# A change to a kernel

A Trainium2 kernel in raw Bass. Each change is traced through the code before it is run; then its result is given, and at the end why.

## The inputs

From the reference program:

~~~python
D_MODEL = 2048
BATCH = 1
SEQ = 256
DEPTH = 1
DEC_BATCH = 8
DEC_SEQ = 8
PAST_LEN = 2048
PAGE_SIZE = 128
LRU_WIDTH = D_MODEL // 2
LRU_BLOCKS = 16
LRU_BLOCK = LRU_WIDTH // LRU_BLOCKS
LRU_C = 8.0
CONV_WIDTH = 4
DN_HEAD_DIM = 128
DN_HEADS = (D_MODEL // 2) // DN_HEAD_DIM
DN_DK = DN_HEAD_DIM
DN_DV = DN_HEAD_DIM
DN_QK = DN_HEADS * DN_DK
DN_VW = DN_HEADS * DN_DV
DN_CHUNK = 64
POOL_WIDTH = D_MODEL // 2
POOL_WINDOWS = (2, 4, 8, 16)
POOL_GROUPS = 4
POOL_GROUP = POOL_WIDTH // POOL_GROUPS
POOL_BUF = 15
D_FF = 4 * D_MODEL
EPS = 1e-6
IN_SPLITS = (LRU_WIDTH, LRU_WIDTH, DN_QK, DN_QK, DN_VW, DN_VW, DN_HEADS, DN_HEADS, POOL_WIDTH, D_MODEL, D_MODEL, D_MODEL)
D_IN = sum(IN_SPLITS)
kernel_name = 'hybrid_rglru_deltanet_pool_step'
~~~

The reference program's inputs, by name, type and shape:

~~~text
x_prompt: float32 [1, 256, 2048]
x_sample: float32 [8, 8, 2048]
state_lru_h: float32 [1, 8, 1024]
state_lru_conv: float32 [1, 8, 3, 1024]
state_dn_s: float32 [1, 8, 8, 128, 128]
state_dn_conv: float32 [1, 8, 3, 3072]
state_pool: float32 [1, 8, 15, 1024]
norm_mix: float32 [1, 2048]
w_in: float32 [1, 2048, 13328]
lru_conv_w: float32 [1, 4, 1024]
lru_conv_b: float32 [1, 1024]
lru_gate_a_w: float32 [1, 16, 64, 64]
lru_gate_a_b: float32 [1, 1024]
lru_gate_x_w: float32 [1, 16, 64, 64]
lru_gate_x_b: float32 [1, 1024]
lru_lambda: float32 [1, 1024]
dn_conv_w: float32 [1, 4, 3072]
dn_a_log: float32 [1, 8]
dn_dt_bias: float32 [1, 8]
dn_norm_w: float32 [1, 128]
pool_w: float32 [1, 4, 256, 256]
pool_scale: float32 [1, 1024]
w_br_lru: float32 [1, 1024, 2048]
w_br_dn: float32 [1, 1024, 2048]
w_br_pool: float32 [1, 1024, 2048]
w_out: float32 [1, 2048, 2048]
norm_mlp: float32 [1, 2048]
w_up: float32 [1, 2048, 8192]
w_down: float32 [1, 8192, 2048]
norm_final: float32 [2048]
~~~

## The kernel

This version passes the check below. Parts that the changes do not touch are left out, as marked.

~~~python
from contextlib import ExitStack
import numpy as np
import concourse.bass as bass
from concourse import mybir
ALU = mybir.AluOpType
ACT = mybir.ActivationFunctionType
F32 = mybir.dt.float32
F32R = mybir.dt.float32r
P = 128
D = 2048
NP, DB, DT = 256, 8, 8
NS = DB * DT
N = NP + NS
# ... lines 14 to 19 left out
GROUPS, GW_ = 4, 256
# ... lines 21 to 27 left out
CB, SMALL_LEVELS = 32, 4
C_MIX, C_MLP, C_FIN, C_CW = 0, KD, 2 * KD, 3 * KD
# ... lines 30 to 34 left out
RING, BANKS = 6, 4
TILE = 4 * 256
# ... lines 37 to 46 left out
class Chain:
    def __init__(self, eng, sem):
        self.eng, self.sem, self.n, self.loop = eng, sem, 0, None
    def link(self, ins):
        ins.then_inc(self.sem, 1)
        self.n += 1
        if self.loop is None:
            self.eng.wait_ge(self.sem, self.n)
        else:
            it, start, first, per = self.loop
            self.eng.wait_ge(self.sem, it * per + (self.n - first * per))
# ... lines 58 to 64 left out
def cols(t, index, width, lo=0, n=None, rows=P):
    n = width if n is None else n
    if isinstance(index, int):
        return t[0:rows, index * width + lo:index * width + lo + n]
    return t[0:rows, bass.ds(index * width + lo, n)]
def build(nc, A):
    with ExitStack() as ctx:
        place = [(nc.sbuf_base + 31) // 32 * 32]
        def sb(name, n, dt=F32):
            t = nc.alloc_sbuf_tensor_at(name, [P, n], dt, offset=place[0])
            place[0] += (4 * n + 31) // 32 * 32
            return t
        at_raw = place[0]
        RAW, HI = sb("raw", RING * TILE), sb("hi", RING * TILE, F32R)
        LO = nc.alloc_sbuf_tensor_at("lo", [P, RING * TILE], F32R, offset=at_raw)
# ... lines 80 to 83 left out
        QKV = sb("qkv", 24 * N)
# ... lines 85 to 91 left out
        PRM = sb("params", NPAR)
        R = sb("rms_scale", N)
        GS = sb("gate", 2 * N)
        RN, BG = sb("qk_scale_rows", N), sb("beta_gamma_rows", N)
        BR = sb("head_rows", 4 * N)
        ROWS = nc.dram_tensor("row_scratch", (4 * HEADS, N), F32, kind="Internal").ap()
# ... lines 98 to 105 stand in the diff
        BM = sb("batch_mask", DB)
        LH0, LHO = sb("lru_h0", KW * DB), sb("lru_h_out", KW * (DB + 1))
        NSP = sb("lru_rate", KW)
        RC = sb("pool_recip", GROUPS * 16)
        F16 = sb("pool_first", 32)
        SMALL = sb("small", 4)
# ... lines 112 to 114 left out
        def scr(lo, n, rows=P):
            return SCR[0:rows, lo:lo + n]
# ... lines 117 to 120 left out
        FM = QKV[:, 18 * N:18 * N + 6 * P]
# ... lines 122 to 124 left out
        BQ, BK, BB, BG_ = (BR[:, i * N:(i + 1) * N] for i in range(4))
        WX = scr(2 * N, 4 * P, NS)
        VT, XX, YY = scr(2 * N, N), scr(3 * N, N), scr(4 * N, N)
        o = 5 * N + 64
        XT, KT, QT, KB, EG, KG1, QG1, WQS, DTM, LT, QKD = (
            scr(o, N), scr(o + N, N), scr(o + 2 * N, N), scr(o + 3 * N, N), scr(o + 4 * N, N),
            scr(o + 5 * N, P), scr(o + 5 * N + P, P), scr(o + 5 * N + 2 * P, 32 * DB), scr(o + 7 * N, N), scr(o + 8 * N, N), scr(o + 9 * N, N))
        o += 10 * N
        VB, KDC = scr(o, 3 * P), scr(o + 6 * P, 3 * P)
# ... lines 134 to 140 stand in the diff
        DD = scr(2730, 2 * N)
        PW = scr(3370, GROUPS * 2 * GW_)
        PI, PO = scr(5418, KW * DB * PB), scr(6378, KW * (DB + 1) * PB)
        ZT, O1 = scr(0, 2 * N), scr(2 * N, 2 * N)
        RO = scr(4 * N, N, 16)
        OSQ = scr(7 * N, 8 * N)
        ZB = scr(7 * N, 8 * N)
# ... lines 148 to 155 left out
        AX = [ctx.enter_context(nc.psum_tensor(f"aux{i}", [P, 512], F32)) for i in range(4)]
        def sem(name):
            return ctx.enter_context(nc.semaphore(name))
        raw_full = [sem(f"raw_full{i}") for i in range(RING)]
        hi_ready = sem("hi_ready")
        lo_ready, tile_used, evacuated = sem("lo_ready"), sem("tile_used"), sem("evacuated")
        (const_loaded, conv_in_loaded, ones_ready, masks_ready, xhi_ready, xlo_ready, sq_used, var_ready, sqrt_ready) = map(sem, (
            "const_loaded", "conv_in_loaded", "ones_ready", "masks_ready", "xhi_ready", "xlo_ready", "sq_used", "var_ready",
            "sqrt_ready"))
        x_loaded = [sem(f"x_loaded{i}") for i in range(8)]
        sqx_ready, sqx_pool, sqx_sum = sem("x_squares"), sem("x_squares_pool"), sem("x_squares_sum")
        prefix_ready, tail_copied, conv_ready, th_ready, qkv_ready = map(sem, (
            "prefix_ready", "tail_copied", "conv_ready", "th_ready", "qkv_ready"))
        (row_a, row_b, row_c, row_d, row_e, row_f, row_g, row_psum, row_cols, row_beg, qk_sq) = map(sem, (
            "row_abs", "row_exp", "row_one_plus", "row_ln", "row_decay", "row_decay_exp", "row_gamma", "row_psum",
            "row_cols", "row_exp_cols", "qk_sq"))
        (gw_loaded, gates_psum, gate_tanh, la_ready, a_ready, m_ready, root_ready, h_ready, lho_copied,
         gsq_ready, gin_ready, gth_ready) = map(sem, (
            "gw_loaded", "gates_psum", "gate_tanh", "log_a_ready", "a_ready", "one_minus_a2", "root_ready",
            "h_ready", "lho_copied", "gelu_sq", "gelu_in", "gelu_tanh"))
        of_ready, ohi_ready, o_ready = sem("of_ready"), sem("ohi_ready"), sem("o_ready")
        gate_ready, merged_ready, mhi_ready, mlo_ready = map(sem, (
# ... lines 178 to 188 stand in the diff
        osq_ready, o_ss_psum, ro_ready, zr_tanh = map(sem, ("o_sq", "o_ss_psum", "o_scale_rows", "z_tanh"))
        x2_loaded, sq2_ready, sq2_used, sq2_sum, xh2_ready, xg2_ready = map(sem, (
            "residual_loaded", "sq2_ready", "sq2_used", "sq2_sum", "xh2_ready", "xg2_ready"))
        hf_ready, hm_ready, out_ready = map(sem, ("relu2_hi", "relu2_lo", "out_ready"))
        (last_half, last_squared, last_summed, last_sums, tok_var, tok_root, tok_rms, rms_spread, gained) = map(sem, (
            "last_half", "last_squared", "last_summed", "last_sums", "token_var", "token_root", "token_rms",
            "rms_spread", "gained"))
        h0_loaded = sem("lru_h0_loaded")
        first_rms, first_spread, ident_ready = sem("first_rms"), sem("first_spread"), sem("ident_ready")
        out_stored, y_stored = sem("out_stored"), sem("y_stored")
        dve_step, act_step, pool_step = sem("dve_step"), sem("act_step"), sem("pool_step")
        block = ctx.enter_context(nc.Block())
        @block.sync
        def _(sp):
# ... lines 203 to 205 left out
            def load(n0, per, it, j, w, row, col):
# ... lines 207 to 210 left out
                rows = w[row:row + 512] if isinstance(row, int) else w[bass.ds(row, 512)]
# ... lines 212 to 275 left out
        def _(pool):
            ch = Chain(pool, pool_step)
            pool.memset(ones[:], 1.0).then_inc(ones_ready, 1)
            def select(t, pattern, base, mult, op=ALU.is_ge, fill=0.0):
                ch.link(pool.affine_select(out=t, in_=t, compare_op=op, fill=fill, base=base,
                                           pattern=pattern, channel_multiplier=mult))
            pool.memset(EONE[:], 0.0)
            pool.memset(PAD[0][:, 0:CW - 1], 0.0)
# ... lines 284 to 291 stand in the diff
            pool.memset(SMALL[:, 0:2], 1.0)
            for g in range(GROUPS):
                pool.memset(RC[:, 16 * g:16 * (g + 1)], 1.0 / (2 << g))
            ch.link(pool.memset(F16[:], 0.0))
# ... lines 296 to 302 left out
            select(ident[:], [[-1, P]], 0, 1, ALU.not_equal, 1.0)
            pool.sem_inc(ident_ready, 1)
            select(SMALL[:, 1:2], [[0, 1]], -HEADS, 1)
            for c in range(2):
                select(MASKI[:, c * P:(c + 1) * P], [[1, P]], 0, -1)
            select(MASKI[:, NP:N], [[1, NS]], 0, -1)
            select(MASKI[:, NP:N], [[-DT, DB], [0, DT]], 0, 1)
# ... lines 310 to 323 stand in the diff
                if i == 5:
                    ins.then_inc(sqx_pool, 1)
                else:
                    ch.link(ins)
            def prefix(ct):
                for m in range(2):
                    ins = pool.tensor_copy(
                        PAD[m][:, NP + 3:347].rearrange("p (b t) -> p b t", b=DB)[:, :, 0:CW - 1],
                        cols(CI, ct, 24, 24 * m, 24).rearrange("p (b t) -> p b t", b=DB))
                ins.then_inc(prefix_ready, 1)
# ... lines 334 to 356 stand in the diff
            ch.link(pool.tensor_tensor(BM[0:NS, 0:4], BM[0:NS, 0:4], BM[0:NS, 4:8], ALU.add))
            pool.sem_inc(masks_ready, 1)
            pool.wait_ge(masks_ready, 1)
            def history(strip, strips_done, ct, evac):
                if strips_done is not None:
                    pool.wait_ge(conv_ready, strips_done)
                    pool.wait_ge(tail_copied, strips_done)
                    prefix(ct)
                pool.wait_ge(evacuated, evac)
                for m in range(2):
                    pool.tensor_copy(cols(CO, ct, 27, 27 * m, 3), PAD[m][:, NP:NP + 3])
                    ins = pool.tensor_copy(
                        cols(CO, ct, 27, 27 * m + 3, 24).rearrange("p (b t) -> p b t", b=DB),
# ... lines 370 to 376 stand in the diff
                if it == 3:
                    return
                pool.wait_ge(h_ready, it + 1)
                for m in range(2):
                    pool.tensor_copy(cols(LHO, it, 18, 9 * m, 1), TR[:, m * N + NP - 1:m * N + NP])
                    ins = pool.tensor_copy(cols(LHO, it, 18, 9 * m + 1, 8),
                                           TR[:, m * N + NP + DT - 1:(m + 1) * N:DT])
                ins.then_inc(lho_copied, 1)
            def gate_weights(it):
                pool.wait_ge(gates_psum, it)
                pool.dma_start(GWT, cols(A["gates"], it, 4 * P)).then_inc(gw_loaded, 16)
# ... lines 388 to 391 left out
            pool.wait_ge(tail_copied, 16)
            pool.dma_start(A["conv_out"], CO).then_inc(out_stored, 16)
            def head_rows_in(h):
                src = bass.AP(ROWS.tensor, ROWS.offset + h * N, [[0, P], [HEADS * N, 4], [1, N]])
# ... lines 396 to 402 stand in the diff
                    .then_inc(ss_loaded, 16)
                pool.wait_ge(khat_ready, h + 1)
                pool.wait_ge(vt_ready, h + 1)
                pool.tensor_tensor(KG1, KB[:, P:2 * P], EG[:, P:2 * P], ALU.mult)
                pool.tensor_tensor(samples_of(WQS, 0), samples_of(KB[:, NP:N], 0), samples_of(EG[:, NP:N], 0), ALU.mult)
                pool.tensor_tensor(QG1, QT[:, P:2 * P], EG[:, P:2 * P], ALU.mult)
                pool.tensor_tensor(samples_of(WQS, DT), samples_of(QT[:, NP:N], 0), samples_of(EG[:, NP:N], 0),
# ... lines 410 to 425 stand in the diff
                ch.link(pool.memset(U12[NS:P, P:2 * P], 0.0))
            def clear_decay():
                ch.link(pool.memset(DTM, 0.0))
                pool.sem_inc(decay_cleared, 1)
            def half(h0):
                ch.link(pool.memset(WQS, 0.0))
# ... lines 432 to 453 left out
            for g in range(GROUPS):
# ... lines 455 to 463 left out
                pool.wait_ge(evacuated, POOL_T + 2 * g + 2 + BANKS)
# ... lines 465 to 480 left out
            for i, (lo, hi) in enumerate(((0, 2), (2, HEADS))):
                src = bass.AP(ZROWS.tensor, ZROWS.offset + lo * N, [[0, P], [1, (hi - lo) * N]])
                pool.dma_start(ZB[:, lo * N:hi * N], src).then_inc(zb_loaded[i], 16)
# ... lines 484 to 542 left out
        def _(act):
            ch = Chain(act, act_step)
# ... lines 545 to 559 left out
            def gained_x(pair):
                act.wait_ge(x_loaded[pair], 16)
                for k in (2 * pair, 2 * pair + 1):
                    act.activation(XH[:, k * N:(k + 1) * N], MG[:, k * N:(k + 1) * N], ACT.Copy,
                                   scale=PRM[:, C_MIX + k:C_MIX + k + 1]).then_inc(xhi_ready, 1)
# ... lines 565 to 579 left out
            def row_scalars(part):
# ... lines 581 to 602 left out
                act.activation(SMALL[:, 3:4], PRM[:, C_ALOG:C_ALOG + 1], ACT.Exp).then_inc(row_b, 1)
# ... lines 604 to 625 left out
            def lru_step(it, k):
# ... lines 627 to 639 left out
                elif k == 2:
                    act.wait_ge(m_ready, it + 1)
                    act.activation(TR, TH, ACT.Sqrt, scale=-1.0).then_inc(root_ready, 1)
                elif k == 3:
                    act.wait_ge(evacuated, it * 4 + (LRU_T + 4 + BANKS))
                    act.activation(GQ[it], GL, ACT.Square).then_inc(gsq_ready, 1)
                elif k == 4:
                    act.wait_ge(gin_ready, it + 1)
                    act.activation(GQ[it], GQ[it], ACT.Tanh, scale=0.7978845608028654).then_inc(gth_ready, 1)
                elif k == 5:
                    act.wait_ge(of_ready, it + 1)
                    act.activation(cols(OH, it, 2 * N), GL, ACT.Copy).then_inc(ohi_ready, 1)
# ... lines 652 to 657 left out
            def gate(it, s, t0, g0):
                act.wait_ge(evacuated, it * 8 + (t0 + 4 * s + 2 + BANKS))
                act.activation(GS[:], GS[:], ACT.Tanh, scale=0.5).then_inc(gate_ready, 1)
# ... lines 661 to 667 stand in the diff
                elif k == 1:
                    act.wait_ge(tok_psum, h + 1)
                    for c, n in enumerate((P, P, NS)):
                        act.activation(VB[0:n, c * P:(c + 1) * P], AX[2][0:n, c * P:(c + 1) * P], ACT.Copy,
                                       scale=cols(COL, h, 1, c * 56 + 16, 1, n))
                    for c, n in enumerate((P, P, NS)):
                        ins = act.activation(KDC[0:n, c * P:(c + 1) * P], AX[3][0:n, c * P:(c + 1) * P], ACT.Copy,
                                             scale=cols(COL, h, 1, c * 56 + 40, 1, n))
                    ins.then_inc(tok_scaled, 1)
                elif k == 15:
                    act.wait_ge(uw_psum, h + 1)
                    act.activation(W0, AX[0][:, 0:P], ACT.Copy).then_inc(w0_ready, 1)
# ... lines 680 to 682 left out
                elif k == 18:
                    act.wait_ge(u1_psum, h + 1)
                    act.activation(U12[:, 0:P], AX[2][:, P:2 * P], ACT.Copy).then_inc(u1_ready, 1)
            def gated(it, n0, t0, h0, after):
                if it == 0:
                    own = {8: [lambda: gate(0, 0, t0, 0)], 9: [lambda: dn_step(h0, 0)], 11: [lambda: dn_step(h0, 1)]}
                else:
                    own = joined({8: [lambda: gate(it, 0, t0, 0)]}, dn_steps(dn_step, it + h0, False))
# ... lines 691 to 708 left out
            def o_squares():
                act.wait_ge(dn_done, HEADS)
                act.activation(OSQ, QKV[:, V0:V0 + 8 * N], ACT.Square).then_inc(osq_ready, 1)
            def z_gate(s):
                act.wait_ge(evacuated, Z_T + 2 * s + 2 + BANKS)
                act.activation(ZT, GS[:], ACT.Tanh, scale=0.5).then_inc(zr_tanh, 1)
# ... lines 715 to 732 left out
            def residual(s):
# ... lines 734 to 737 left out
                for m in range(2):
                    ins = act.activation(cols(XH, s, 2 * N, m * N, N), cols(X2, s, 2 * N, m * N, N), ACT.Copy,
                                         scale=cols(PRM, s, 2, C_MLP + m, 1))
# ... lines 741 to 755 left out
            def last_squares(d):
# ... lines 757 to 759 left out
                if d < 6:
                    for c in (2 * d, 2 * d + 1):
                        ins = act.activation(MG[:, c * N:(c + 1) * N], X2[:, c * N:(c + 1) * N], ACT.Copy,
                                             scale=PRM[:, C_FIN + c:C_FIN + c + 1])
# ... lines 764 to 779 left out
        def _(dve):
            ch = Chain(dve, dve_step)
# ... lines 782 to 784 left out
            def tt(out, a, b, op):
                return dve.tensor_tensor(out, a, b, op)
            def ts(out, a, s1, op0, s2=None, op1=None):
                return dve.tensor_scalar(out, a, s1, s2, op0, op1) if op1 is not None else \
                    dve.tensor_scalar(out, a, s1, None, op0)
# ... lines 790 to 990 left out
            def lru_step(it, k):
# ... lines 992 to 1034 left out
                else:
                    dve.wait_ge(ohi_ready, it + 1)
                    tt(cols(OL, it, 2 * N), GL, cols(OH, it, 2 * N).bitcast(F32), ALU.subtract).then_inc(o_ready, 1)
# ... lines 1038 to 1049 left out
            def gate(n0, t0, it, s):
                tile_done(n0, 12, it, 6 * s + 3)
                dve.wait_ge(evacuated, it * 8 + (t0 + 4 * s + BANKS))
                for m in range(2):
                    tt(GS[:, m * N:(m + 1) * N], MB[m][:, 0:N], R[:], ALU.mult).then_inc(evacuated, 1)
            def merge(n0, t0, g0, it, s, branch):
# ... lines 1056 to 1063 left out
                dve.wait_ge(evacuated, it * 8 + (t0 + 4 * s + 4 + BANKS))
# ... lines 1065 to 1068 left out
                    return
                ins.then_inc(merged_ready, 1)
                dve.wait_ge(mhi_ready, it * 2 + (s + 1))
                stt(cols(ML, it, 4 * N, 2 * s * N, 2 * N), sums, 0.5,
# ... lines 1073 to 1092 stand in the diff
                    if h % 4 == 0:
                        dve.wait_ge(decay_cleared, h // 4 + 1)
# ... lines 1095 to 1100 stand in the diff
                    tt(KB, KT, BB, ALU.mult).then_inc(khat_ready, 1)
# ... lines 1102 to 1168 stand in the diff
                elif k == 16:
                    dve.wait_ge(s1_psum, h + 1)
                    tt(VB[0:NS, 2 * P:3 * P], VB[0:NS, 2 * P:3 * P], AX[1][0:NS, 2 * P:3 * P], ALU.subtract) \
                        .then_inc(r2_ready, 1)
                elif k == 17:
                    dve.wait_ge(w1_psum, h + 1)
                    tt(VB[:, P:2 * P], VB[:, P:2 * P], AX[1][:, P:2 * P], ALU.subtract).then_inc(r1_ready, 1)
                    link(dve.tensor_copy(U12[0:NS, P:2 * P], AX[0][0:NS, 2 * P:3 * P]))
                    tt(WX.rearrange("p (b v) -> p b v", b=4), U12[0:NS, None, P:2 * P].to_broadcast([NS, 4, P]),
                       BM[0:NS, 0:4, None].to_broadcast([NS, 4, P]), ALU.mult).then_inc(w_ready, 1)
                elif k == 19:
                    dve.wait_ge(fin_psum, h + 1)
# ... lines 1181 to 1187 left out
                    ins.then_inc(dn_done, 1)
            def gated(it, n0, t0, g0, h0, branch, after):
                gate0, merge0 = lambda: gate(n0, t0, it, 0), lambda: merge(n0, t0, g0, it, 0, branch)
                dn = [lambda k=k: dn_step(h0, k) for k in range(20)]
                own = {8: [gate0], 10: [merge0]}
                if h0 is not None and it == 0:
                    own = {8: [gate0, dn[0]], 10: [dn[1]], 11: [dn[3], merge0, dn[4]], 12: [dn[5], dn[6]]}
                elif h0 is not None:
                    own = joined(own, dn_steps(dn_step, it + h0, False))
# ... lines 1197 to 1213 left out
            def pool_sums(g):
                w = 2 << g
                tile_done(POOL_N, 16, 0, 4 * g + 3)
                if g == 0:
                    dve.wait_ge(ss_stored, 4 * 32)
# ... lines 1219 to 1223 left out
                dve.wait_ge(evacuated, POOL_T + 2 * g + 2 + BANKS)
                dve.wait_ge(pfx_ready, g + 1)
                src = ups
                for i in range(g + 1):
                    dst = (SA, SB_)[i % 2].rearrange("p (m c) -> p m c", m=2)
                    lo, s = (2 << i) - 1, 1 << i
# ... lines 1230 to 1328 left out
            def mlp(it, after):
                own = {8 + 4 * s: [lambda s=s: relu2(it, s)] for s in range(4)}
# ... lines 1331 to 1367 left out
        def _(pe):
# ... lines 1369 to 1373 left out
            def tile(n0, per, t0, tper, it, j, t, kb, blocks, xh, xl, wait=None, between=(), half=None):
# ... lines 1375 to 1378 left out
                for m in range(2):
                    if kb == 0:
                        pe.wait_ge(evacuated, it * tper + (t0 + t + m + 1))
                    for k in range(4):
                        at = slot * TILE + k * 256 + m * P
# ... lines 1384 to 1395 left out
            def first_tile(j):
                g, s = j // 2, j % 2
                def part(weights, acts, first, last):
                    for k in range(4 * g, 4 * g + 4):
# ... lines 1400 to 1403 left out
                        for m in range(2):
                            at = j % RING * TILE + k % 4 * 256 + m * P
# ... lines 1406 to 1430 left out
            def beta_a(j):
                slot = (BA_N + j) % RING
                pe.wait_ge(lo_ready, BA_N + j + 1 + RING)
                for k in range(8 * j, 8 * j + 8):
                    at, g = slot * TILE + k % 8 * P, 32 * (k % 4)
# ... lines 1436 to 1447 left out
            def strip(n0, per, t0, tper, it, j, t, xh, xl, waits=None, tiles=4, between=None):
                for i in range(tiles):
                    tile(n0, per, t0, tper, it, j + i, t, 4 * i, 4 * tiles, xh, xl,
                         None if waits is None else waits(i), (between or {}).get(j + i, ()))
# ... lines 1452 to 1484 left out
                ins.then_inc(gates_psum, 1)
            def lru(it, between):
                strip(LRU_N, 8, LRU_T, 4, it, 0, 0, XH, XL, between=between)
                strip(LRU_N, 8, LRU_T, 4, it, 4, 2, XH, XL, between=between)
# ... lines 1489 to 1499 stand in the diff
                if k == 1:
                    if first:
# ... lines 1502 to 1510 stand in the diff
                        pe.transpose(AX[2][:, c * P:(c + 1) * P], wide_v[:, c * P:(c + 1) * P], ident[:])
                        ins = pe.transpose(AX[3][:, c * P:(c + 1) * P], wide_k[:, c * P:(c + 1) * P], ident[:])
                    ins.then_inc(tok_psum, 1)
                elif k < 15 and k % 2:
# ... lines 1515 to 1537 stand in the diff
                    pe.wait_ge(qg_ready, h + 1)
                    pe.wait_ge(ss_loaded, h * 16 + 16)
                    mm(AX[0][:, 0:P], XT[:, 0:P], VB[:, 0:P])
# ... lines 1541 to 1547 left out
                elif k == 16:
# ... lines 1549 to 1552 left out
                    mm(AX[3][:, 0:P], W0, QKD[:, 0:P]).then_inc(s1_psum, 1)
                elif k == 17:
                    pe.wait_ge(s1_ready, h + 1)
                    pe.wait_ge(r2_ready, h + 1)
                    mm(AX[1][:, P:2 * P], KG1, S1)
                    mm(AX[0][:, 2 * P:3 * P], wide_x[:, 2 * P:3 * P], VB[:, 2 * P:3 * P]).then_inc(w1_psum, 1)
                elif k == 18:
                    pe.wait_ge(r1_ready, h + 1)
                    mm(AX[2][:, P:2 * P], XT[:, P:2 * P], VB[:, P:2 * P]).then_inc(u1_psum, 1)
                elif k == 19:
                    pe.wait_ge(w_ready, h + 1)
                    pe.wait_ge(u1_ready, h + 1)
# ... lines 1565 to 1572 left out
                    ins.then_inc(fin_psum, 1)
            def gated(it, n0, t0, h0, first, o0, between=None):
# ... lines 1575 to 1582 left out
                for s in range(2):
                    strip(n0, 12, t0, 8, it, 6 * s, 4 * s, XH, XL, between=between)
                    strip(n0, 12, t0, 8, it, 6 * s + 4, 4 * s + 2, OH, OL,
                          waits=(lambda i: (o_ready, o0 + 2 * (i + 1))) if first is not None and s == 0 else None,
# ... lines 1587 to 1590 left out
            def pool_product(g):
# ... lines 1592 to 1597 left out
                for m in range(2):
                    for k in range(2):
                        at = (2 * g + k) * GW_ + m * P
# ... lines 1601 to 1662 left out
def kernel(x_prompt, x_sample, state_lru_h, state_lru_conv, state_dn_s, state_dn_conv, state_pool,
# ... lines 1664 to 1699 left out
    rows = lambda k, n: r["out_" + k].reshape(P, -1, n).transpose(2, 1, 0).reshape(n, -1)
# ... lines 1701 to 1708 left out
~~~

## The check

Each version is built for the chip and then run in the instruction-level simulator with its race detector on. The run must end, and the outputs must be finite and agree with the reference within bounds. A version can fail by a data race, a semaphore race, a deadlock, NaN or inf, wrong values, a read of memory that it has not written, or a refusal by the build. The simulator fills memory that was never written with NaN and refuses most reads of bytes that still belong to an earlier tile.

## Change 1, to the kernel above

~~~diff
--- before.py
+++ after.py
@@ -98,8 +98,11 @@
         ZROWS = nc.dram_tensor("z_row_scratch", (HEADS, N), F32, kind="Internal").ap()
         COL = sb("token_columns", 3 * 56)
         MASKI = sb("mask_incl", N)
-        LM = sb("level_masks", 2 * P)
-        CM = sb("block_masks", 6 * CB)
+        FAR = sb("far_masks", 2 * P)
+        PAIRS = sb("pair_masks", 5 * CB)
+        UNIT = sb("unit_blocks", CB)
+        TRI = sb("triangle_masks", 7 * CB)
+        OWN = sb("own_block", 6)
         ident, ones = sb("ident", P), sb("ones", P)
         EONE = sb("one_column", 32)
         SELW = sb("sample_tokens", P)
@@ -134,7 +137,14 @@
         W0, U12, S1, WS = scr(o + 9 * P, P), scr(o + 10 * P, 2 * P), scr(o + 12 * P, P), scr(o + 13 * P, P)
         SS = scr(o + 14 * P, DB * P)
         QKS = scr(2 * N + 3 * N + 64 + 2 * N, 2 * N).rearrange("p (g n) -> p g n", g=2)[:, :, NP:N]
-        XTC, XXC, YYC = W0[:, 0:3 * CB], U12[:, 0:3 * CB], YY[:, 0:3 * CB]
+        LP, LS, LP32 = LT[:, 0:P], LT[:, P:P + NS], LT[:, P + NS:N]
+        LP4, LP5, XXS = XX[:, 0:P], XX[:, P:2 * P], XX[:, 2 * P:N]
+        BTF, YYS, YP, XQ = YY[:, 0:P], YY[:, P:P + NS], YY[:, P + NS:2 * P], YY[:, 2 * P:N]
+        XTQ, XXQ = XQ[:, 0:CB], XQ[:, CB:2 * CB]
+        PAIR = scr(5 * N, 2 * CB)
+        A5, UPQ = W0[:, 0:2 * CB], W0[:, 2 * CB:4 * CB]
+        BT5, PAIR5 = U12[:, 0:P], U12[:, P:P + 2 * CB]
+        LD1 = QKD[:, P:2 * P]
         assert o + 22 * P == 24 * N
         UP = scr(0, 910)
         SA, SB_ = scr(910, 910), scr(1820, 910)
@@ -178,11 +188,13 @@
             "gate_ready", "merged_ready", "merged_hi_ready", "merged_lo_ready"))
         (decay_cleared, rows_loaded, dt_ready, dt_exp, dtm_ready, qg_ready, khat_ready, vt_ready, tok_psum, tok_scaled,
          x_cleared, x_ready, y_psum, y_ready, z_psum, uw_psum, w0_ready, s1_psum, s1_ready, ws_ready,
-         w1_psum, w_ready, fin_psum, dn_done, ss_loaded, ss_stored, r2_ready, r1_ready, u1_psum, u1_ready) = map(sem, (
+         w1_psum, w_ready, fin_psum, dn_done, ss_loaded, ss_stored, r2_ready, r1_ready, u1_psum, u1_ready,
+         lp_ready, lp_far, xq_done, xt_placed) = map(sem, (
             "dn_decay_cleared", "dn_rows_loaded", "dn_decay_in", "dn_decay_exp", "dn_decay_masked", "dn_qg", "dn_khat",
             "dn_v_copied", "dn_tok_psum", "dn_tok_scaled", "dn_x_cleared", "dn_x", "dn_y_psum", "dn_y",
             "dn_z_psum", "dn_uw_psum", "dn_w0", "dn_s1_psum", "dn_s1", "dn_ws", "dn_w1_psum", "dn_w", "dn_fin_psum",
-            "dn_done", "dn_state_loaded", "dn_state_stored", "dn_rhs_samples", "dn_rhs", "dn_u1_psum", "dn_u1"))
+            "dn_done", "dn_state_loaded", "dn_state_stored", "dn_rhs_samples", "dn_rhs", "dn_u1_psum", "dn_u1",
+            "dn_packed_rows", "dn_far_blocks", "dn_small_blocks", "dn_blocks_placed"))
         pool_loaded, pfx_ready, ptail_copied, d_ready, py_psum = map(sem, (
             "pool_loaded", "pool_prefix", "pool_tail", "pool_d", "pool_psum"))
         rows_stored, z_rows_stored, zb_loaded = sem("rows_stored"), sem("z_rows_stored"), [sem("z_rows_loaded0"), sem("z_rows_loaded1")]
@@ -284,8 +296,7 @@
             pool.memset(PAD[1][:, 0:CW - 1], 0.0)
             pool.memset(ident[:], 0.0)
             pool.memset(MASKI[:], 1.0)
-            pool.memset(LM[:], 1.0)
-            pool.memset(FM[:, 0:5 * P], 1.0)
+            pool.memset(FM, 1.0)
             pool.memset(BM[:], 1.0)
             pool.memset(SELW[:], 0.0)
             pool.memset(SEG, 1.0)
@@ -310,14 +321,41 @@
             select(MASKI[:, NP:N], [[DT, DB], [0, DT]], DT - 1, -1)
             select(BM[:], [[-DT, DB]], 0, 1)
             select(BM[:], [[DT, DB]], DT - 1, -1)
-            def level_mask(level):
-                s = 2 << level
-                m = FM[:, (level + 1) * P:(level + 2) * P] if level < SMALL_LEVELS else \
-                    LM[:, (level - SMALL_LEVELS) * P:(level - SMALL_LEVELS + 1) * P]
-                nb = P // (2 * s)
-                select(m, [[-2 * s, nb], [0, 2 * s]], -s, 1)
-                select(m, [[2 * s, nb], [0, 2 * s]], 2 * s - 1, -1)
-                select(m, [[0, nb], [-1, 2 * s]], s - 1, 0)
+            fm = FM.rearrange("p (m j c) -> p m j c", m=6, j=4)
+            near = QKV[:, 18 * N + 6 * P:18 * N + 6 * P + 6 * CB]
+            def same_block(i):
+                s, m = 2 << i, FM[:, i * P:(i + 1) * P]
+                select(m, [[-s, P // s], [0, s]], 0, 1)
+                select(m, [[s, P // s], [0, s]], s - 1, -1)
+            def far_masks():
+                pool.tensor_tensor(FAR[:, 0:P], FM[:, 5 * P:6 * P], FM[:, 4 * P:5 * P], ALU.subtract)
+                pool.tensor_scalar(FAR[:, P:2 * P], FM[:, 5 * P:6 * P], -1.0, 1.0, ALU.mult, ALU.add)
+                ch.link(pool.tensor_copy(OWN[:, 0:4], FM[:, 4 * P:5 * P:CB]))
+                pool.tensor_tensor(OWN[:, 4:6], OWN[:, 0:2], OWN[:, 2:4], ALU.add)
+                ch.link(pool.tensor_copy(FM[:, 5 * P:6 * P], FM[:, 4 * P:5 * P]))
+                select(FM[:, 5 * P:6 * P], [[-1, P]], 0, 1)
+            def near_masks():
+                ch.link(pool.tensor_tensor(fm[:, :, 0:2, :], fm[:, :, 0:2, :], fm[:, :, 2:4, :], ALU.add))
+                ch.link(pool.tensor_tensor(near.rearrange("p (m c) -> p m c", m=6), fm[:, :, 0, :], fm[:, :, 1, :], ALU.add))
+                pool.tensor_tensor(PAIRS[:, CB:5 * CB], near[:, CB:5 * CB], near[:, 0:4 * CB], ALU.subtract)
+                ch.link(pool.tensor_tensor(FM[:, 0:2 * CB], ident[:, 0:2 * CB], ident[:, 2 * CB:4 * CB], ALU.add))
+                ch.link(pool.tensor_tensor(UNIT[:], FM[:, 0:CB], FM[:, CB:2 * CB], ALU.add))
+                pool.tensor_tensor(PAIRS[:, 0:CB], near[:, 0:CB], UNIT[:], ALU.subtract)
+                ch.link(pool.tensor_tensor(TRI[:, 6 * CB:7 * CB], near[:, 4 * CB:5 * CB], near[:, 5 * CB:6 * CB], ALU.subtract))
+                ch.link(pool.tensor_tensor(TRI[:, 6 * CB:7 * CB], TRI[:, 6 * CB:7 * CB], UNIT[:], ALU.add))
+            def triangles():
+                lower, upper = near[:, 5 * CB:6 * CB], TRI[:, 6 * CB:7 * CB]
+                for i in range(4):
+                    halves = lambda t: t.rearrange("p (q t x) -> p q t x", t=2, x=2 << i)
+                    for t, tri in ((0, lower), (1, upper)):
+                        ins = pool.tensor_tensor(halves(TRI[:, i * CB:(i + 1) * CB])[:, :, t, :],
+                                                 halves(near[:, i * CB:(i + 1) * CB])[:, :, t, :], halves(tri)[:, :, t, :],
+                                                 ALU.mult)
+                ch.link(ins)
+                for i in range(4):
+                    r = slice(CB * i, CB * (i + 1))
+                    ch.link(pool.tensor_copy(TRI[r, 4 * CB:5 * CB], (lower, upper)[i % 2][r, :]))
+                    ch.link(pool.tensor_copy(TRI[r, 5 * CB:6 * CB], (lower, upper)[i // 2][r, :]))
             def add_squares(i):
                 pool.wait_ge(sqx_ready, i + 1)
                 ins = pool.tensor_tensor(QKV[:, 0:2 * N], QKV[:, 0:2 * N], QKV[:, 2 * i * N:2 * (i + 1) * N], ALU.add)
@@ -334,23 +372,12 @@
             add_squares(1)
             pool.dma_start(CI, A["conv_in"]).then_inc(conv_in_loaded, 16)
             pool.dma_start(GWT, A["gates"][:, 0:4 * P]).then_inc(gw_loaded, 16)
-            level_mask(0)
             add_squares(2)
             add_squares(3)
-            level_mask(1)
             add_squares(4)
             add_squares(5)
             pool.wait_ge(conv_in_loaded, 16)
             prefix(0)
-            for level in range(2, 6):
-                level_mask(level)
-            select(FM[:, 0:P], [[-2, P // 2], [0, 2]], 0, 1)
-            select(FM[:, 0:P], [[2, P // 2], [0, 2]], 0, -1)
-            select(FM[:, 0:P], [[0, P // 2], [1, 2]], -1, 0)
-            ch.link(pool.tensor_copy(FM[:, 5 * P:6 * P], ident[:]))
-            fm = FM.rearrange("p (m j c) -> p m j c", m=6, j=4)
-            ch.link(pool.tensor_tensor(fm[:, :, 0:2, :], fm[:, :, 0:2, :], fm[:, :, 2:4, :], ALU.add))
-            ch.link(pool.tensor_tensor(CM.rearrange("p (m c) -> p m c", m=6), fm[:, :, 0, :], fm[:, :, 1, :], ALU.add))
             ch.link(pool.tensor_scalar(SMALL[:, 2:3], SMALL[:, 1:2], -1.0, 1.0, ALU.mult, ALU.add))
             ch.link(pool.tensor_copy(SELW[:, 0:NS].rearrange("p (b t) -> p b t", b=DB),
                                      ident.rearrange("p (b x) -> p b x", b=DB)[:, :, 0:DT]))
@@ -370,7 +397,11 @@
                         PAD[m][:, NP + 3:347].rearrange("p (b t) -> p b t", b=DB)[:, :, DT:DT + 3])
                 ins.then_inc(tail_copied, 1)
             history(0, None, 0, 2 + BANKS)
-            with pool.Fori(1, 12) as s:
+            for s, build_masks in ((1, lambda: (same_block(0), same_block(1))), (2, lambda: (same_block(2), same_block(3))),
+                                   (3, lambda: (same_block(4), same_block(5))), (4, far_masks), (5, near_masks), (6, triangles)):
+                build_masks()
+                history(s, s, s * 2, s * 2 + (2 + BANKS))
+            with pool.Fori(7, 12) as s:
                 history(s, s, s * 2, s * 2 + (2 + BANKS))
             def lru(it):
                 history(it + 12, it + 12, it * 2 + 24, it * 4 + (LRU_T + 2 + BANKS))
@@ -396,7 +427,9 @@
                 pool.dma_start(BR.rearrange("p (r n) -> p r n", r=4), src).then_inc(rows_loaded, 16)
             def head(h, following):
                 pool.wait_ge(dt_exp, h + 1)
-                pool.tensor_tensor(DTM, DTM, MASKI[:], ALU.mult).then_inc(dtm_ready, 1)
+                pool.tensor_tensor(DTM, DTM, MASKI[:], ALU.mult)
+                ch.link(pool.tensor_scalar(LP32, MASKI[:, 0:P], -1.0, 1.0, ALU.mult, ALU.add))
+                pool.tensor_tensor(LD1, LD1, LP32, ALU.mult).then_inc(dtm_ready, 1)
                 if h % 4:
                     pool.wait_ge(ss_stored, h * 32)
                 pool.dma_start(SS.rearrange("p (b v) -> p b v", b=DB), A["s_in"][:, h].rearrange("b k v -> k b v")) \
@@ -410,16 +443,26 @@
                                    ALU.mult).then_inc(qg_ready, 1)
                 if h + 1 < HEADS:
                     head_rows_in(h + 1)
+                pool.wait_ge(lp_ready, h + 1)
+                pool.tensor_tensor(LP4, LP, FAR[:, 0:P], ALU.mult)
+                pool.tensor_tensor(LP5, LP, FAR[:, P:2 * P], ALU.mult).then_inc(lp_far, 1)
+                pool.wait_ge(xq_done, h + 1)
+                ch.link(pool.tensor_tensor(UPQ.rearrange("p (u c) -> p u c", u=2), XQ.rearrange("p (u c) -> p u c", u=2),
+                                           TRI[:, None, 6 * CB:7 * CB].to_broadcast([P, 2, CB]), ALU.mult))
+                for u in range(2):
+                    ins = pool.tensor_tensor(XT[:, u * P:(u + 1) * P].rearrange("p (j c) -> p j c", j=4),
+                                             UPQ[:, None, u * CB:(u + 1) * CB].to_broadcast([P, 4, CB]),
+                                             OWN[:, 0:4, None].to_broadcast([P, 4, CB]), ALU.mult)
+                ins.then_inc(xt_placed, 1)
                 pool.wait_ge(dn_done, h + 1)
                 pool.dma_start(A["s_out"][:, h].rearrange("b k v -> k b v"),
                                SS.rearrange("p (b v) -> p b v", b=DB)).then_inc(ss_stored, 16)
                 pool.dma_start(A["p_out"][h], S1).then_inc(ss_stored, 16)
-                if following:
-                    pool.memset(XT[:, 0:NP], 0.0)
-                    pool.memset(XX[:, 0:NP], 0.0).then_inc(x_cleared, 1)
             def clear_rows():
                 pool.memset(XT, 0.0)
-                ch.link(pool.memset(XX[:, 0:NP], 0.0))
+                pool.memset(LS, 0.0)
+                pool.memset(XXS, 0.0)
+                ch.link(pool.memset(YYS, 0.0))
                 pool.sem_inc(x_cleared, 1)
                 pool.memset(QKD[NS:P, NP:N], 0.0)
                 pool.memset(VB[NS:P, 2 * P:3 * P], 0.0)
@@ -661,7 +704,8 @@
             def dn_step(h, k):
                 if k == 0:
                     act.wait_ge(dt_ready, h + 1)
-                    act.activation(DTM, DTM, ACT.Exp).then_inc(dt_exp, 1)
+                    act.activation(DTM, DTM, ACT.Exp)
+                    act.activation(LD1, LD1, ACT.Exp, scale=-1.0).then_inc(dt_exp, 1)
                     act.wait_ge(rows_loaded, 16 * (h + 1))
                     act.activation(EG, BG_, ACT.Exp)
                     act.activation(VT, cols(QKV, h, N, V0), ACT.Copy).then_inc(vt_ready, 1)
@@ -1073,20 +1117,15 @@
                     cols(MH, it, 4 * N, 2 * s * N, 2 * N).bitcast(F32), ALU.mult, ALU.subtract) \
                     .then_inc(mlo_ready, 1)
             both = ((P, slice(0, NP)), (NS, slice(NP, N)))
-            def beside(t, i, j):
-                return t[CB * i:CB * (i + 1), 0:NP].rearrange("p (u x) -> p u x", u=2)[:, :, CB * j:CB * (j + 1)]
-            def diagonal(t, i, units=None):
-                if units == 2 or i >= 2:
-                    return beside(t, i, i)
-                tail = t[CB * i:CB * (i + 1), CB * i:CB * i + 2 * P + CB]
-                return bass.AP(tail.tensor, tail.offset, [list(tail.ap[0]), [P, 3], [1, CB]])
-            def blocks(t, i):
-                n = 3 if i < 2 else 2
-                return t[CB * i:CB * (i + 1), 0:n * CB].rearrange("p (u c) -> p u c", u=n)
-            def mask(m, i=None):
-                if i is None:
-                    return CM[:, None, m * CB:(m + 1) * CB].to_broadcast([P, 2, CB])
-                return CM[CB * i:CB * (i + 1), None, m * CB:(m + 1) * CB].to_broadcast([CB, 3 if i < 2 else 2, CB])
+            def two(t):
+                return t.rearrange("p (u c) -> p u c", u=2)
+            def spread(out, t, n, at):
+                return tt(out.rearrange("p (j c) -> p j c", j=n), t[:, None, :].to_broadcast([P, n, CB]),
+                          OWN[:, at:at + n, None].to_broadcast([P, n, CB]), ALU.mult)
+            def pairs(i, rows):
+                return PAIRS[0:rows, None, i * CB:(i + 1) * CB].to_broadcast([rows, 2, CB])
+            def triangle(i):
+                return TRI[:, None, i * CB:(i + 1) * CB].to_broadcast([P, 2, CB])
             def dn_step(h, k):
                 if k == 0:
                     dve.wait_ge(rows_loaded, 16 * (h + 1))
@@ -1095,6 +1134,7 @@
                     for c, (n, lo, hi) in enumerate(((P, 0, P), (P, P, 2 * P), (NS, NP, N))):
                         ins = ts(DTM[0:n, lo:hi], BG_[0:n, lo:hi], cols(COL, h, 1, c * 56 + 8, 1, n),
                                  ALU.subtract, 0.0, ALU.min)
+                    ins = ts(LD1, BG_[:, P:2 * P], cols(COL, h, 1, 56 + 8, 1), ALU.subtract, 0.0, ALU.max)
                     ins.then_inc(dt_ready, 1)
                     link(tt(KT, cols(QKV, h, N, 8 * N), BK, ALU.mult))
                     tt(QT, cols(QKV, h, N), BQ, ALU.mult)
@@ -1102,67 +1142,72 @@
                 elif k == 1:
                     dve.wait_ge(tok_psum, h + 1)
                     dve.wait_ge(dtm_ready, h + 1)
-                    tt(LT[:, 0:NP], AX[0][:, 0:NP], DTM[:, 0:NP], ALU.mult)
-                    link(tt(LT[0:NS, NP:N], AX[1][0:NS, N:N + NS], DTM[0:NS, NP:N], ALU.mult))
-                    for i in range(4):
-                        ins = tt(blocks(YYC, i), diagonal(LT, i), mask(0, i), ALU.mult)
-                    link(ins)
-                    tt(XTC[:, 0:2 * CB].rearrange("p (u c) -> p u c", u=2), mask(5),
-                       YYC[:, 0:2 * CB].rearrange("p (u c) -> p u c", u=2), ALU.subtract)
-                    link(tt(XTC[0:NS, 2 * CB:3 * CB], CM[0:NS, 5 * CB:6 * CB], YYC[0:NS, 2 * CB:3 * CB], ALU.subtract))
-                    dve.transpose(XXC[:, 0:2 * CB], XTC[:, 0:2 * CB])
-                    dve.transpose(XXC[0:NS, 2 * CB:3 * CB], XTC[0:NS, 2 * CB:3 * CB]).then_inc(x_ready, 1)
+                    tt(LP, AX[0][:, 0:P], DTM[:, 0:P], ALU.mult)
+                    link(tt(LP32, AX[0][:, P:2 * P], LD1, ALU.mult))
+                    link(tt(LP, LP, LP32, ALU.add))
+                    dve.sem_inc(lp_ready, 1)
+                    tt(LS[0:NS, :], AX[1][0:NS, N:N + NS], DTM[0:NS, NP:N], ALU.mult)
+                    link(tt(LP32.rearrange("p (j c) -> p j c", j=4), LP.rearrange("p (j c) -> p j c", j=4),
+                            OWN[:, 0:4, None].to_broadcast([P, 4, CB]), ALU.mult))
+                    tt(two(YYS[0:NS, :]), two(LS[0:NS, :]), pairs(0, NS), ALU.mult)
+                    link(tt(YP, LP32[:, 0:2 * CB], LP32[:, 2 * CB:4 * CB], ALU.add))
+                    tt(XT[0:NS, NP:N], ident[0:NS, 0:NS], YYS[0:NS, :], ALU.subtract)
+                    link(tt(PAIR[:, 0:CB], YP[:, 0:CB], YP[:, CB:2 * CB], ALU.add))
+                    link(tt(PAIR[:, CB:2 * CB], PAIR[:, 0:CB], PAIRS[:, 0:CB], ALU.mult))
+                    link(tt(XTQ, UNIT[:], PAIR[:, CB:2 * CB], ALU.subtract))
+                    dve.transpose(XXS[0:NS, :], XT[0:NS, NP:N])
+                    link(dve.transpose(XXQ, XTQ))
+                    link(tt(two(PAIR), two(XQ), triangle(0), ALU.mult))
+                    dve.sem_inc(x_ready, 1)
+                    spread(BTF, PAIR[:, 0:CB], 4, 0)
                     for n, c in both:
                         tt(QKD[0:n, c], AX[1][0:n, c], DTM[0:n, c], ALU.mult)
                 elif k < 15 and k % 2:
                     level = (k - 3) // 2
                     dve.wait_ge(y_psum, h * 6 + (level + 1))
                     if level < SMALL_LEVELS:
-                        ins = tt(YYC[:, 0:2 * CB].rearrange("p (u c) -> p u c", u=2),
-                                 AX[0][:, 0:2 * CB].rearrange("p (u c) -> p u c", u=2), mask(level + 1), ALU.mult)
+                        ins = tt(YP[:, 0:CB], AX[0][:, 0:CB], PAIRS[:, (level + 1) * CB:(level + 2) * CB], ALU.mult)
                         if level < 2:
-                            ins = tt(YYC[0:NS, 2 * CB:3 * CB], AX[0][0:NS, 2 * CB:3 * CB],
-                                     CM[0:NS, (level + 1) * CB:(level + 2) * CB], ALU.mult)
-                    else:
-                        m = LM[:, (level - SMALL_LEVELS) * P:(level - SMALL_LEVELS + 1) * P]
-                        ins = tt(YY[:, 0:NP].rearrange("p (c i) -> p c i", c=2),
-                                 AX[1][:, 0:NP].rearrange("p (c i) -> p c i", c=2),
-                                 m[:, None, :].to_broadcast([P, 2, P]), ALU.mult)
-                    ins.then_inc(y_ready, 1)
+                            ins = tt(two(YYS[0:NS, :]), two(AX[0][0:NS, CB:CB + NS]), pairs(level + 1, NS), ALU.mult)
+                        ins.then_inc(y_ready, 1)
+                        return
+                    n = CB << (level - SMALL_LEVELS)
+                    dve.tensor_copy(YP[:, 0:n], AX[1][:, 0:n]).then_inc(y_ready, 1)
+                    if level == 5:
+                        dve.wait_ge(xt_placed, h + 1)
+                        for i in (0, 2):
+                            at, own, other = CB * (i + 1), slice(CB * i, CB * (i + 1)), slice(CB * (i + 1), CB * (i + 2))
+                            dve.transpose(XT[own, at:at + CB], PAIR[other, 0:CB])
+                            dve.tensor_copy(XT[own, P + at:P + at + CB], PAIR[own, 0:CB])
                 elif k < 15:
                     level = (k - 4) // 2
                     dve.wait_ge(z_psum, h * 6 + (level + 1))
-                    if level < SMALL_LEVELS - 1:
-                        ins = tt(XTC[:, 0:2 * CB], XTC[:, 0:2 * CB], AX[0][:, P:P + 2 * CB], ALU.subtract)
-                        c = slice(2 * CB, 3 * CB)
+                    if level < SMALL_LEVELS:
+                        ins = tt(XXQ, XXQ, AX[0][:, P:P + CB], ALU.subtract)
+                        if level < 2:
+                            ins = tt(XT[0:NS, NP:N], XT[0:NS, NP:N], AX[0][0:NS, P + CB:P + CB + NS], ALU.subtract)
+                        link(ins)
+                        ins = dve.transpose(XTQ, XXQ)
                         if level == 0:
-                            ins = tt(XTC[0:NS, c], XTC[0:NS, c], AX[0][0:NS, P + 2 * CB:P + 3 * CB], ALU.subtract)
-                        if level == 1:
-                            for i in range(2):
-                                r = slice(CB * i, CB * (i + 1))
-                                ins = tt(XT[r, NP + CB * i:NP + CB * (i + 1)], XTC[r, c], AX[0][r, P + 2 * CB:P + 3 * CB],
-                                         ALU.subtract)
+                            ins = dve.transpose(XXS[0:NS, :], XT[0:NS, NP:N])
                         link(ins)
-                        ins = dve.transpose(XXC[:, 0:2 * CB], XTC[:, 0:2 * CB])
-                        if level == 0:
-                            ins = dve.transpose(XXC[0:NS, c], XTC[0:NS, c])
-                        ins.then_inc(x_ready, 1)
-                    elif level == SMALL_LEVELS - 1:
-                        link(tt(XTC[:, 0:2 * CB], XTC[:, 0:2 * CB], AX[0][:, P:P + 2 * CB], ALU.subtract))
-                        for i in range(4):
-                            ins = dve.transpose(diagonal(XX, i, 2), XTC[CB * i:CB * (i + 1), 0:2 * CB]
-                                                .rearrange("p (u c) -> p u c", u=2))
-                        ins.then_inc(x_ready, 1)
-                        for i in range(4):
-                            dve.tensor_copy(diagonal(XT, i, 2), XTC[CB * i:CB * (i + 1), 0:2 * CB]
-                                            .rearrange("p (u c) -> p u c", u=2))
+                        link(tt(two(PAIR), two(XQ), triangle(level + 1), ALU.mult))
+                        dve.sem_inc(x_ready, 1)
+                        spread(BTF, PAIR[:, 0:CB], 4, 0)
+                        if level == SMALL_LEVELS - 1:
+                            link(tt(two(PAIR5), two(XQ), triangle(5), ALU.mult))
+                            dve.sem_inc(xq_done, 1)
+                            spread(BT5, PAIR5[:, 0:CB], 4, 0)
+                            spread(A5, PAIR5[:, CB:2 * CB], 2, 4)
+                    elif level == SMALL_LEVELS:
+                        ts(A5[CB:2 * CB, 0:CB], AX[3][CB:2 * CB, 0:CB], -1.0, ALU.mult)
+                        ts(A5[2 * CB:3 * CB, CB:2 * CB], AX[3][2 * CB:3 * CB, 0:CB], -1.0, ALU.mult).then_inc(x_ready, 1)
+                        link(ts(PAIR[:, 0:CB], AX[3][:, 0:CB], -1.0, ALU.mult))
+                        dve.transpose(BT5[CB:2 * CB, 0:CB], PAIR[0:CB, 0:CB])
+                        dve.transpose(BT5[2 * CB:3 * CB, 3 * CB:4 * CB], PAIR[3 * CB:4 * CB, 0:CB])
                     else:
-                        ins = tt(XT[:, 0:NP], XT[:, 0:NP], AX[3][:, 0:NP], ALU.subtract)
-                        if level < 5:
-                            link(ins)
-                            for i in (0, 2):
-                                ins = dve.transpose(beside(XX, i + 1, i), beside(XT, i, i + 1))
-                        ins.then_inc(x_ready, 1)
+                        ts(XT[0:2 * CB, 0:NP].rearrange("p (u x) -> p u x", u=2)[:, :, 2 * CB:4 * CB],
+                           two(AX[3][0:2 * CB, 2 * CB:6 * CB]), -1.0, ALU.mult).then_inc(x_ready, 1)
                 elif k == 15:
                     dve.wait_ge(uw_psum, h + 1)
                     dve.tensor_copy(WS, AX[2][:, 2 * P:3 * P]).then_inc(ws_ready, 1)
@@ -1489,11 +1534,6 @@
             for it in range(4):
                 lru(it, {7: [(7, lambda: gates(it))]})
             wide_x, wide_k, wide_v = (scr(lo, 3 * P) for lo in (5 * N + 64, 6 * N + 64, 2 * N))
-            def tiles32(level):
-                for u in range(3 if level < 2 else 2):
-                    for i in range(4 if u < 2 else 2):
-                        yield (u, i, slice(CB * i, CB * (i + 1)), slice(CB * u, CB * (u + 1)),
-                               slice(u * P + CB * i, u * P + CB * (i + 1)))
             def dn_step(h, k, first):
                 def mm(out, a, b):
                     return pe.matmul(out, a, b, start=True, stop=True)
@@ -1502,9 +1542,10 @@
                         pe.wait_ge(o_ready, first)
                     pe.wait_ge(khat_ready, h + 1)
                     pe.wait_ge(vt_ready, h + 1)
-                    pe.wait_ge(x_cleared, h + 1)
+                    pe.wait_ge(x_cleared, h // 4 + 1)
+                    mm(AX[0][:, 0:P], KT[:, 0:P], KB[:, 0:P])
+                    mm(AX[0][:, P:2 * P], KB[:, P:2 * P], KT[:, P:2 * P])
                     for lo in (0, P):
-                        mm(AX[0][:, lo:lo + P], KT[:, lo:lo + P], KB[:, lo:lo + P])
                         mm(AX[1][:, lo:lo + P], KT[:, lo:lo + P], QT[:, lo:lo + P])
                     mm(AX[1][:, NP:NP + P].rearrange("p (g n) -> p g n", g=2), wide_k[:, NP:NP + P], QKS)
                     for c in range(3):
@@ -1515,23 +1556,28 @@
                     level = (k - 3) // 2
                     pe.wait_ge(x_ready, h * 7 + (level + 1))
                     if level < SMALL_LEVELS:
-                        for u, i, r, c, at in tiles32(level):
-                            ins = mm(AX[0][r, c], LT[r, at], XXC[r, c])
+                        ins = mm(AX[0][:, 0:CB], LP32, PAIR[:, CB:2 * CB])
+                        if level < 2:
+                            ins = mm(AX[0][0:NS, CB:CB + NS], LS, XXS)
+                    elif level == SMALL_LEVELS:
+                        pe.wait_ge(tok_scaled, h + 1)
+                        pe.wait_ge(lp_far, h + 1)
+                        ins = mm(AX[1][:, 0:CB], LP4, PAIR[:, CB:2 * CB])
                     else:
-                        if level == SMALL_LEVELS:
-                            pe.wait_ge(tok_scaled, h + 1)
-                        for lo in (0, P):
-                            ins = mm(AX[1][:, lo:lo + P], LT[:, lo:lo + P], XX[:, lo:lo + P])
+                        ins = mm(AX[1][:, 0:2 * CB], LP5, A5)
                     ins.then_inc(y_psum, 1)
                 elif k < 15:
                     level = (k - 4) // 2
                     pe.wait_ge(y_ready, h * 6 + (level + 1))
                     if level < SMALL_LEVELS:
-                        for u, i, r, c, at in tiles32(level):
-                            ins = mm(AX[0][r, P + CB * u:P + CB * (u + 1)], YYC[r, c], XTC[r, c])
+                        ins = mm(AX[0][:, P:P + CB], BTF, YP[:, 0:CB])
+                        if level < 2:
+                            ins = mm(AX[0][0:NS, P + CB:P + CB + NS], YYS, XT[:, NP:N])
+                    elif level == SMALL_LEVELS:
+                        ins = mm(AX[3][:, 0:CB], BTF, YP[:, 0:CB])
                     else:
-                        for lo in (0, P):
-                            ins = mm(AX[3][:, lo:lo + P], YY[:, lo:lo + P], XT[:, lo:lo + P])
+                        mm(AX[3][0:2 * CB, 0:P], YP, BT5)
+                        ins = mm(AX[3][:, P:P + 2 * CB], BT5, YP)
                     ins.then_inc(z_psum, 1)
                 elif k == 15:
                     pe.wait_ge(x_ready, h * 7 + 7)
~~~

### Trace

1. The hunks, in order.
- Allocation: LM and CM go; FAR, PAIRS, UNIT, TRI and OWN arrive.
- Aliases: LT splits into LP/LS/LP32, XX into LP4/LP5/XXS, YY into BTF/YYS/YP/XQ. PAIR is `scr(5 * N, 2 * CB)`, A5/UPQ lie in W0, BT5/PAIR5 in U12, LD1 in QKD.
- Semaphores: lp_ready, lp_far, xq_done, xt_placed.
- Pool: masks are built in three new functions between histories 1 to 6, and the Fori starts at 7. `head` gains LD1, LP4/LP5 and XT placement. `clear_rows` clears less, and the per-head clear goes.
- ACT: a second Exp, on LD1.
- DVE and PE: dn_step k=0 to 14 is rewritten, and x_cleared is waited at `h // 4 + 1`.

2. Space. New columns are 256+160+32+224+6 against 256+192, so 928 bytes more per partition after rounding. The full total cannot be formed.

3. Are the mask contents right? `same_block(i)` leaves ones in blocks of 2<<i, so i=5 gives 64. FAR is 64-blocks minus 32-blocks, and one minus 64-blocks. OWN[p,j] is p//32==j; OWN[:,4:6] gives the block's parity. `near` folds four column blocks into 32 columns; near[4] is all ones, near[5] is the lower triangle with its diagonal. PAIRS[0] is near[0]-UNIT and PAIRS[4] is near[4]-near[3]. TRI[0] alternates lower and upper by 2 columns, TRI[3] by 16, TRI[4] by partition block, TRI[5] by pair of blocks. Each dependent Pool operation has a `ch.link` between. The masks are correct.

4. masks_ready is incremented before these masks exist. Can DVE read them early? First DVE use is k=1, after `dve.wait_ge(dtm_ready, h + 1)`; Pool gives dtm_ready in `head`, after linked triangles. FAR is read only by Pool. Ordered.

5. FM and near lie in QKV 18N to 21N. Does conv output land there during building? With strip s filling columns 2sN onward, 18N belongs to strip 9, whose prefix Pool gives in history(9), after history(6). The strip-to-column lines are left out; the printed lines show no conflict. add_squares stops at 12N.

6. LD1. DVE computes max(g_j-g_p, 0), ACT takes exp of its negative, Pool multiplies by 1-MASKI, which is j<p. The product with `KB[:, P:2P]`, `KT[:, P:2P]` is the true lower matrix A1. DTM with chunk 0 gives the transpose of A0 in the upper part. dt_ready, dt_exp and dtm_ready each ride on the last instruction of their engine. QKD is rewritten by DVE only after the LD1 read. Its earlier PE readers precede fin_psum, which DVE waited on at k=19.

7. One merge by hand, level 0. PAIR[:,CB:] holds XXQ with first halves lower (X0_11) and second halves upper (X1_22 transposed). LP32 transposed times it gives A0_21 X0_11 for second rows, first columns, and A1_21' X1_22' for the opposite corner. PAIRS[1] keeps exactly those. BTF transposed supplies X0_22 and X1_11', so the product is subtracted from XXQ, and XTQ is its blockwise transpose. Level 3 uses PAIRS[4] and TRI[3], then installs TRI[4]. The arithmetic holds.

8. Level 4: AX[3] odd blocks are -X0[odd,even], even blocks -X1'[even,odd], before the sign. A5[32:64,0:32] takes block 1 and A5[64:96,32:64] block 2. BT5 takes transposed block 0 at rows 32:64 and block 3 at rows 64:96, columns 96:128. Level 5: `mm(AX[3][0:2 * CB, 0:P], YP, BT5)` puts X0' in columns 64:128, the next matmul puts X1' in 128:192, and DVE reads 64:192. Both land in XT[0:64] at columns 64:128 of each unit. Correct.

9. Semaphore counts per head. x_ready: k=1, levels 0 to 3, 4, 5 make 7; PE waits 1 to 6 and then `h * 7 + 7`. y_psum, y_ready and z_psum are 6 each. lp_ready, lp_far, xq_done and xt_placed are one each. x_cleared is now once per half; the old count of one clear plus three following, twice, shows clear_rows runs at heads 0 and 4, so `h // 4 + 1` is met.

10. Can Pool and the chain deadlock? Pool reaches `lp_ready` after dt_exp, khat and vt, none of which needs Pool's later work. PE level 4 needs lp_far, DVE level 5 needs xt_placed, and Pool's xq_done comes from DVE level 3. No cycle.

11. Aliases under concurrency. Pool writes UPQ in W0[:,64:128] while DVE writes A5 in 0:64: disjoint. ACT writes W0 after uw_psum, which follows x_ready 7, which follows xt_placed. DVE spreads BTF after releasing x_ready; PE reads BTF only after the later y_ready. BT5 is patched before the level 5 y_ready. A5's patch after its spread is separated by y_ready and z_psum. WX covers XX[0:64 rows, 0:192] only, so XXS's cleared rows survive.

12. PAIR5 writes all 128 rows of U12[:,P:P+64], and Pool zeroed U12[NS:P, P:2P] only once per half. Is that zero still needed? The k=19 lines are left out in part. QKD[NS:P, NP:N] is cleared and remains zero, KDC's lower rows are never cleared in the now fully printed `clear_rows`, and WX has only NS rows. A full-height sample product with QKD multiplies finite residue by zero. No printed line turns the residue into an error.

13. XX[:,0:64] is no longer cleared, yet `wide_v` for c=2 reads it. Those columns reach only rows 64:128 of AX[2][:,2P:3P], and ACT reads `0:n` with n=64. Whether head 0 finds them written depends on omitted scratch lines. Pool's LP4 write follows lp_ready, after tok_psum.

14. PSUM. Level 0 PE writes AX[0] while DVE reads AX[1] for QKD: different banks. Level 4 writes AX[1] after DVE's QKD, AX[3] after tok_scaled. The second AX[3] read by DVE finishes before y_ready of level 5. The Trainium skill's rule to guard PSUM by bank × quadrant (PSUM page) is met.

15. DVE hazards. The vector page says its drain does not make a same-engine read-after-write safe. Each dependent pair here has a link: LP, LP32, YP, PAIR, XTQ, XXQ, PAIR5. `tt(XT[0:NS, NP:N], ident..., YYS...)` follows YP's link, which also covers YYS. Two-input operations start at one quadrant, and cross-quadrant transposes have one input.

16. Forecast: counts, algebra and ordering close on the printed lines. The riskiest new access is PAIR5 over the cleared U12 rows, closed by `pool.memset(QKD[NS:P, NP:N], 0.0)`; the unclosed remainder is omitted scratch lines and the space total. A pass is expected.

Verdict before the run: it passes the check (chance of passing: 80 in 100).

### Result

The version passed the check. It also gave the right result on a Trainium2 chip.

## Why change 1 passed

A near version failed with a data race:

~~~text
RaceCondition: Serialization hazard (Pool instruction with Q7 core 2 reading SBUF partitions 32-47 then Pool instruction with Q7 core 0 reading SBUF partitions 32-47): the earlier instruction is Pool instruction #140 and engine Pool is only synchronized with Pool instructions through #126 when the current instruction issues; two Q7 cores both reading, or both writing, the same 16 SBUF partitions at the same time can corrupt data and hang the Pool engine (seen on trn2 hardware). Make the Pool engine wait for the earlier instruction's completion before it issues the current one.
Earlier instruction:
[cut]
~~~

From that version to this one:

~~~diff
--- before.py
+++ after.py
@@ -349,10 +349,12 @@
                     halves = lambda t: t.rearrange("p (q t x) -> p q t x", t=2, x=2 << i)
                     for t, tri in ((0, lower), (1, upper)):
-                        pool.tensor_tensor(halves(TRI[:, i * CB:(i + 1) * CB])[:, :, t, :],
-                                           halves(near[:, i * CB:(i + 1) * CB])[:, :, t, :], halves(tri)[:, :, t, :], ALU.mult)
+                        ins = pool.tensor_tensor(halves(TRI[:, i * CB:(i + 1) * CB])[:, :, t, :],
+                                                 halves(near[:, i * CB:(i + 1) * CB])[:, :, t, :], halves(tri)[:, :, t, :],
+                                                 ALU.mult)
+                ch.link(ins)
                 for i in range(4):
                     r = slice(CB * i, CB * (i + 1))
-                    pool.tensor_copy(TRI[r, 4 * CB:5 * CB], (lower, upper)[i % 2][r, :])
-                    pool.tensor_copy(TRI[r, 5 * CB:6 * CB], (lower, upper)[i // 2][r, :])
+                    ch.link(pool.tensor_copy(TRI[r, 4 * CB:5 * CB], (lower, upper)[i % 2][r, :]))
+                    ch.link(pool.tensor_copy(TRI[r, 5 * CB:6 * CB], (lower, upper)[i // 2][r, :]))
             def add_squares(i):
                 pool.wait_ge(sqx_ready, i + 1)
~~~

The fragile place is the end of `triangles()`, where Pool changes the start partition of its operands. The eight `tensor_tensor` calls over `TRI` and `near` span 128 partitions from start 0, so core 2 serves 32-47. The copy for `i = 1` starts at partition 32, so core 0 reads that same range of `near` or `TRI`.

Issue order does not stop core 0 from starting while core 2 still reads. `ch.link(ins)` makes Pool wait for the last product before any copy. The link on each copy separates starts 0, 32, 64 and 96, and separates the last copies from the full-height work of the next `history` (which instruction of it would collide is not run).

The near version lacked all of these links. Its message names core 2 and then core 0, both reading 32-47, with #140 earlier and Pool synchronized only through #126. It does not print the pair. The earlier one is likely a product of the `TRI` loop, since the copies for `i = 0` cover only 32 partitions and use no core 2; the later one is likely the first copy for `i = 1`.

The deciding rule, two cores both reading, or both writing, the same 16 partitions at once, comes from the message. The Trainium skill's GPSIMD page supplies the missing barrier between Pool instructions, but describes it for stale reads.

The trace in hindsight. The forecast was right. Step 1 miscounts: the masks are built by four new functions, `same_block`, `far_masks`, `near_masks` and `triangles`, not three. Nothing in the verdict rests on that count. The space growth recounts to 928 bytes, `FM` with `near` ends at 21N, and `x_ready` rises 7 per head. None of the steps decided the real risk: step 3 says "Each dependent Pool operation has a `ch.link` between", which is true but tests only data dependence, while the hazard here is read against read. Steps 7, 8, 9 and 14 close the algebra, counts and banks. Step 5 rested on left-out strip lines, steps 12 and 13 partly on left-out lines. The pass shows that the doubts of steps 12 and 13 and the open space total cause no failure under the check.

To carry over. When added Pool instructions start at a different partition from their Pool neighbours, map each operand's partitions to cores counted from its own start, and look for a completion wait at every change of start, even where both sides only read.
